# A change to a kernel

A Trainium2 kernel in Tile. Each change is traced through the code before it is run; then its result is given, and at the end why.

## The inputs

From the reference program:

~~~python
D_MODEL = 1024
BATCH = 1
SEQ = 2048
DEPTH = 1
CHUNK = 64
N_MIXERS = 2
N_POOL_LAYERS = (DEPTH + N_MIXERS - 1) // N_MIXERS
N_GLA_LAYERS = DEPTH // N_MIXERS
POOL_WIDTH = D_MODEL
POOL_WINDOWS = (2, 4, 8, 16)
POOL_GROUPS = len(POOL_WINDOWS)
POOL_GROUP_DIM = POOL_WIDTH // POOL_GROUPS
GLA_HEADS = 4
GLA_KEY_WIDTH = D_MODEL // 2
GLA_VALUE_WIDTH = D_MODEL
GLA_HEAD_K = GLA_KEY_WIDTH // GLA_HEADS
GLA_HEAD_V = GLA_VALUE_WIDTH // GLA_HEADS
GLA_GATE_RANK = 16
GLA_GATE_NORMALIZER = 16.0
GLA_IN_WIDTH = 2 * GLA_KEY_WIDTH + 2 * GLA_VALUE_WIDTH + GLA_GATE_RANK
RMS_EPS = 1e-6
GRID_W = 64
NA_W = D_MODEL // 2
NA_HEAD_DIM = 64
NA_HEADS = NA_W // NA_HEAD_DIM
NA_KH = 8
NA_KW = 16
ML_W = D_MODEL // 2
ML_HEADS = 4
ML_HEAD_DIM = ML_W // ML_HEADS
MIX_W = NA_W + ML_W
ML_CHUNK = 64
CONV_W = 5
EPS = 1e-6
IN_SPLITS = (NA_W,) * 4 + (ML_W,) * 5 + (ML_HEADS,) * 4
IN_W = 4 * NA_W + 5 * ML_W + 4 * ML_HEADS
_drawn_inputs = setup_inputs
def setup_inputs(seed=0):
    out = dict(first_inputs(seed))
    for name, value in second_inputs(seed + 1).items():
        if name != "x":
            out[name + "_2"] = value
    return out
def setup_inputs(seed=0):
    import zlib
    import numpy as np
    out = dict(_drawn_inputs(seed))
    spreads = {}
    factors = {'norm_w': 3.917,
     'pool_group_b': 5.295,
     'final_norm_w': 2.858,
     'b_ada_2': 4.042,
     'norm_w_2': 2.854,
     'conv_b_2': 64.0,
     'rpb_2': 8.0,
     'ml_norm_w_2': 3.64}
    for name, (base, spread) in spreads.items():
        noise = np.random.default_rng([zlib.crc32(name.encode()), seed]).standard_normal(out[name].shape)
        drawn = base * np.exp(spread * noise) if base else spread * noise
        out[name] = __import__('jax').numpy.asarray(drawn.astype(out[name].dtype))
    for name, factor in factors.items():
        out[name] = (out[name] * factor).astype(out[name].dtype)
    return out
~~~

## The kernel

This version passes the check below. Parts that the changes do not touch are left out, as marked.

~~~python
from contextlib import ExitStack, contextmanager
import numpy as np
import concourse.bass as bass
from concourse import mybir
F32 = mybir.dt.float32
F32R = mybir.dt.float32r
I32 = mybir.dt.int32
AF = mybir.ActivationFunctionType
ALU = mybir.AluOpType
PSUM = bass.MemoryType.PSUM
DRAM = bass.MemoryType.DRAM
T = 2048
D = 1024
HT = 1024
NEG = -1.0e30
EPS = 1e-6
EMC = 4.0 * float(np.sqrt(128.0))
V_NW, V_GB, V_PS, V_FW, V_NW2, V_FN2 = 0, 8, 16, 24, 32, 40
V_BADA = 48
V_BIN = 72
V_CW = 96
V_CB = 136
V_MLN = 144
NV = 148
C_ID, C_MF, C_MB = 0, 128, 256
NCST = 384
C_CORR, C_CM = 0, 64
NCS2 = C_CM + 80
CM_COLS = ([i * 128 for i in range(8)] + [1536 + i * 128 for i in range(4)]
           + [2048 + i * 128 for i in range(8)] + [4096 + i * 128 for i in range(4)])
CMQ, CMK, CMZ, CMM, CMY = 0, 4, 8, 12, 20
ORD = (6, 7, 4, 5, 2, 3, 0, 1)
ZO = (0, 1, 2, 3, 4, 5, 6, 7)
NA2 = [("c", CMK), ("c", CMQ), ("c", CMK + 1), ("c", CMQ + 1), ("c", CMK + 2), ("c", CMQ + 2), ("c", CMK + 3), ("c", CMQ + 3), ("t", 0), ("t", 1)]
ML2 = [("c", CMM), ("t", 3), ("t", 2)] + [("c", CMM + i) for i in range(1, 8)]
PRJ = NA2 + ML2 + [("t", 4), ("t", 5)]
NAO = [(2, 0), (3, 0), (2, 1), (3, 1), (2, 2), (3, 2), (2, 3), (3, 3), (1, 0), (1, 1), (1, 2), (1, 3)]
MLO = [x for m in range(8) for x in ((0, 7 + m), (1, m))] + [(0, 15), (1, 8)]
LATE = 10
VL = 8
YN = (2, 2, 3, 4, 4, 5, 5, 5)
KR0 = (0, 4, 12, 20)
NKR = (12, 16, 16, 12)
KC0 = (0, 8, 24, 40)
KCW = (24, 32, 32, 24)
CC = (0, 1, 1, 2)
CCW = (24, 32, 24)
def body(nc, tc, a, out):
    ctx = ExitStack()
    def pool(name, **k):
        return ctx.enter_context(tc.tile_pool(name=name, **k))
    cp = pool("const", bufs=1)
    wp = pool("wts", bufs=2)
    dp = pool("dram", bufs=1, space=DRAM)
    pacc = pool("pacc", bufs=2, space=PSUM)
    pps = pool("pps", bufs=1, space=PSUM)
    def acc():
        return pacc.tile([128, 512], F32, name="acc", tag="acc")
    @contextmanager
    def prio(base):
        old = tc.cur_priority
        tc.cur_priority = base
        yield
        tc.cur_priority = old
    def ps(tag="mn"):
        return pps.tile([128, 512], F32, name="ps", tag=tag, bufs={"ms": 1, "mn": 2, "ns": 1, "nt": 1, "no": 1}[tag])
    vec = cp.tile([128, NV], F32, name="vec")
    nc.sync.dma_start(vec, a["vec"])
    cst = cp.tile([128, NCST], F32, name="cst")
    ident = cst[:, C_ID:C_ID + 128]
    ones = cp.tile([128, 128], F32, name="ones")
    nc.vector.memset(ones, 1.0)
    qb = cp.tile([128, 4], F32, name="qb")
    nc.vector.tensor_scalar(out=qb, in0=vec[:, V_BIN:V_BIN + 4], scalar1=0.125, scalar2=None, op0=ALU.mult)
    def col(c, n=1):
        return vec[:, c:c + n]
    d_wp = [dp.tile([128, 8, 128], F32, name=f"d_wp{j}") for j in range(8)]
    d_h = [[dp.tile([128, HT], F32, name=f"d_h{n}_{x}") for x in range(2)] for n in range(8)]
    d_q = [dp.tile([128, 4, 2, 512], F32, name=f"d_q{i}") for i in range(4)]
    d_k = [dp.tile([2, 2, 64, T], F32, name=f"d_k{i}") for i in range(4)]
    d_z = [[dp.tile([128, HT], F32, name=f"d_z{i}_{x}") for x in range(2)] for i in range(8)]
    d_ml = dp.tile([8, 128, T], F32, name="d_ml")
    d_nv = dp.tile([T, 1024], F32, name="d_nv")
    d_mv = dp.tile([T, 512], F32, name="d_mv")
    d_mo = dp.tile([T, 512], F32, name="d_mo")
    d_r = [dp.tile([128, T], F32, name=f"d_r{i}") for i in range(4)]
    d_rm = [dp.tile([4, 128, HT], F32, name=f"d_rm{x}") for x in range(2)]
    d_h1 = [dp.tile([128, 512], F32, name=f"d_h1_{c}") for c in range(16)]
    d_u = dp.tile([128, 128], F32, name="d_u")
    d_f = [dp.tile([128, HT], F32, name=f"d_f{n}") for n in range(8)]
    d_h2 = [dp.tile([128, HT], F32, name=f"d_h2_{k}") for k in range(8)]
    d_dc = dp.tile([2, 128, 1], F32, name="d_dc")
    d_ti = [dp.tile([8, 16, 23, CCW[x]], F32, name=f"d_ti{x}") for x in range(3)]
    d_tf = [dp.tile([8, 16, 15, CCW[x]], F32, name=f"d_tf{x}") for x in range(3)]
    mod = cp.tile([128, 24], F32, name="mod")
    cs = cp.tile([128, 8], F32, name="cs")
    def split(hi, lo, src, scale=None):
        if scale is None:
            nc.scalar.copy(hi, src)
            nc.vector.tensor_tensor(out=lo, in0=src, in1=hi.bitcast(F32), op=ALU.subtract)
        else:
            nc.scalar.activation(out=hi, in_=src, func=AF.Copy, scale=scale)
            nc.vector.scalar_tensor_tensor(out=lo, in0=src, scalar=scale, in1=hi.bitcast(F32), op0=ALU.mult,
                                           op1=ALU.subtract)
    def load_w(src, width=128, kparts=8, scale=None):
        kp = 4 if width == 128 else 2
        pieces = []
        for k0 in range(0, kparts, kp):
            raw = wp.tile([128, 544], F32, name="wraw", tag="wraw", bufs=2)[:, 0:kp * width]
            nc.sync.dma_start(raw, src[:, k0 * width:(k0 + kp) * width])
            w = wp.tile([128, 2, 544], F32R, name="whl", tag="whl", bufs=4)
            split(w[:, 0, 0:kp * width], w[:, 1, 0:kp * width], raw, scale)
            pieces.append(w)
        return lambda x, k: pieces[k // kp][:, x, (k % kp) * width:(k % kp) * width + width]
    def proj_ko(w, xs, tag=None, ks=range(8)):
        ps_ = [ps(t) for t in tag] if tag else [acc(), acc()]
        for k in ks:
            for b in range(2):
                s = slice(b * 512, b * 512 + 512)
                nc.tensor.matmul(ps_[b], w(0, k), xs[k][:, 0, s], start=(k == ks[0]), stop=False)
                nc.tensor.matmul(ps_[b], w(0, k), xs[k][:, 1, s], start=False, stop=False)
                nc.tensor.matmul(ps_[b], w(1, k), xs[k][:, 0, s], start=False, stop=(k == ks[-1]))
        return [(ps_[b], slice(b * 512, b * 512 + 512)) for b in range(2)]
    def proj_cm(w, xs, tag=None):
        for b in range(2):
            p = ps(tag) if tag else acc()
            s = slice(b * 512, b * 512 + 512)
            for k in range(8):
                nc.tensor.matmul(p, w(0, k), xs[k][:, 0, s], start=(k == 0), stop=False)
                nc.tensor.matmul(p, w(0, k), xs[k][:, 1, s], start=False, stop=False)
                nc.tensor.matmul(p, w(1, k), xs[k][:, 0, s], start=False, stop=(k == 7))
            yield p, s
    def rsqrt(pool_, v, shape, tag, last=None):
        y = pool_.tile(shape, F32, name=tag + "y", tag=tag + "y")
        t = pool_.tile(shape, F32, name=tag + "t", tag=tag + "t")
        yi = y.bitcast(I32)
        nc.vector.tensor_scalar(out=yi, in0=v.bitcast(I32), scalar1=1, scalar2=None, op0=ALU.logical_shift_right)
        nc.vector.tensor_scalar(out=yi, in0=yi, scalar1=-1.0, scalar2=float(0x5F3759DF), op0=ALU.mult, op1=ALU.add)
        for it in range(3):
            nc.vector.scalar_tensor_tensor(out=t, in0=y, scalar=-0.5, in1=y, op0=ALU.mult, op1=ALU.mult)
            nc.vector.tensor_tensor(out=t, in0=t, in1=v, op=ALU.mult)
            nc.vector.scalar_tensor_tensor(out=last if (last is not None and it == 2) else y, in0=t, scalar=1.5,
                                           in1=y, op0=ALU.add, op1=ALU.mult)
        return y if last is None else last
    def token_sums(*sq, n=8, tag="mn"):
        p = ps(tag) if tag else acc()
        for b in range(n):
            for x, q in enumerate(sq):
                nc.tensor.matmul(p[:, b:b + 1], q[:, b * 128:b * 128 + 128], ones[:, 0:1], start=(x == 0),
                                 stop=(x == len(sq) - 1))
        return p[:, 0:n]
    def bcast(r, dst, n=8, tag="mn"):
        nc.vector.tensor_tensor(out=dst.rearrange("p (b t) -> p b t", t=128), in0=ident[:, None, :].to_broadcast([128, n, 128]),
                                in1=r[:, :, None].to_broadcast([128, n, 128]), op=ALU.mult)
        for b0 in range(0, n, 4):
            p = ps(tag) if tag else acc()
            for b in range(4):
                nc.tensor.matmul(p[:, b * 128:b * 128 + 128], ones, dst[:, (b0 + b) * 128:(b0 + b) * 128 + 128],
                                 start=True, stop=True)
            nc.scalar.copy(dst[:, b0 * 128:b0 * 128 + 512], p)
    def fold(g, upool, whole=False):
        us = []
        if whole:
            u = upool(F32)
            g_ = bigt(512)
            for c in range(2):
                nc.sync.dma_start(u[:, c], a["uT"][g * 2 + c])
                nc.sync.dma_start(g_[:, c * 256:c * 256 + 256], a["gw"][g * 2 + c])
            todo = [(u[:, c], g_[:, c * 256:c * 256 + 256]) for c in range(2)]
        else:
            for c in range(2):
                raw = bigt()
                nc.sync.dma_start(raw, a["uT"][g * 2 + c])
                u = upool()
                split(u[:, 0], u[:, 1], raw)
                us.append(u)
            raw = bigt(512)
            for c in range(2):
                nc.sync.dma_start(raw[:, c * 256:c * 256 + 256], a["gw"][g * 2 + c])
            gw = bigt().bitcast(F32R).rearrange("p (x c n) -> p x c n", x=2, c=2)
            split(gw[:, 0].rearrange("p c n -> p (c n)"), gw[:, 1].rearrange("p c n -> p (c n)"), raw)
            todo = [(us[c][:, x], gw[:, y, c]) for c in range(2) for x, y in ((0, 0), (0, 1), (1, 0))]
        st = [bigt().rearrange("p (k n) -> p k n", n=256) for _ in range(2)]
        for k2 in range(4):
            p = ps("mn")
            for kk in range(2):
                k = k2 * 2 + kk
# ... lines 188 to 194 left out
    def ada_start(ct):
        nc.sync.dma_start(ct, bass.AP(tensor=a["c"].tensor, offset=0, ap=[[0, 128], [1, D]]))
        nc.scalar.activation(out=ct, in_=ct, func=AF.Silu)
    def ada_rows(j, ct, w):
        nc.sync.dma_start(w, a["wada"][j])
        nc.vector.tensor_tensor_reduce(out=w, in0=w, in1=ct, scale=1.0, scalar=0.0, op0=ALU.mult,
                                       op1=ALU.add, accum_out=mod[:, j:j + 1])
    def ada_end():
        nc.vector.tensor_tensor(out=mod, in0=mod, in1=col(V_BADA, 24), op=ALU.add)
        nc.vector.scalar_tensor_tensor(out=cs, in0=mod[:, 8:16], scalar=1.0, in1=col(V_NW2, 8), op0=ALU.add, op1=ALU.mult)
        nc.vector.tensor_tensor(out=cs, in0=cs, in1=col(V_FW, 8), op=ALU.mult)
    def tables(x, tb, cs2):
        if True:
            W = CCW[x]
# ... lines 209 to 223 left out
    def act_tile(dt=F32R):
        return ap.tile([128, 2, HT], dt, name="act", tag="act")
    def bigt(n=HT):
        return big.tile([128, HT + 16], F32, name="big", tag="big")[:, 0:n]
    tc.cur_priority = 1000000
    r1c = [cp.tile([128, 8], F32, name=f"r1c{x}") for x in range(2)]
    rrc = [cp.tile([128, 8], F32, name=f"rrc{x}") for x in range(2)]
    def h2_half(hf, rrb=None):
        hs = []
        for k in range(8):
            x = act_tile()
            if hf == 1:
                h = x[:, 1].bitcast(F32)
                nc.sync.dma_start(h, d_h2[k])
                nc.scalar.copy(x[:, 0], h)
                (nc.gpsimd if k % 4 == 3 else nc.vector).tensor_tensor(out=x[:, 1], in0=h, in1=x[:, 0].bitcast(F32),
                                                                       op=ALU.subtract)
# ... lines 241 to 250 left out
            else:
                nc.scalar.activation(out=h, in_=h, func=AF.Identity, bias=sh)
                nc.scalar.copy(x[:, 0], h)
                nc.gpsimd.tensor_tensor(out=x[:, 1], in0=h, in1=x[:, 0].bitcast(F32), op=ALU.subtract)
            hs.append(x)
        return hs
    def h2_early(k, rrb):
        h = bigt()
        nc.sync.dma_start(h, d_h[k][1])
        nc.vector.scalar_tensor_tensor(out=h, in0=h, scalar=cs[:, k:k + 1], in1=rrb, op0=ALU.mult, op1=ALU.mult)
        nc.scalar.activation(out=h, in_=h, func=AF.Identity, bias=mod[:, k:k + 1])
        nc.sync.dma_start(d_h2[k], h)
    with tc.tile_pool(name="b1y", bufs=8) as yp, tc.tile_pool(name="b1", bufs=1) as bp:
        halo = bp.tile([128, 8, 16], F32, name="halo")
        nc.vector.memset(halo, 0.0)
        cs2 = bp.tile([128, NCS2], F32, name="cs2")
        def x_tiles(hf):
            xs = []
            sums = [bp.tile([128, HT], F32, name="ssq", tag="ssq"), bp.tile([128, HT], F32, name="ssq2", tag="sg")][:2 - hf]
            for k in range(8):
                x = act_tile()
                if hf == 0:
                    raw = yp.tile([128, 2, HT], F32, name="xraw", tag="y")
# ... lines 274 to 292 left out
        def x_norm(sums):
            p = token_sums(*sums)
            v = bp.tile([128, 8], F32, name="v8", tag="v8")
            nc.vector.tensor_scalar(out=v, in0=p, scalar1=1.0 / D, scalar2=EPS, op0=ALU.mult, op1=ALU.add)
            r = rsqrt(bp, v, [128, 8], "rs8")
            rbc = bp.tile([128, HT], F32, name="rbc", tag="rbc")
            bcast(r, rbc)
            return rbc
        def h_norm(hf, ss1, ss2):
            p = token_sums(ss1)
            v = bp.tile([128, 8], F32, name="v8", tag="v8")
# ... lines 304 to 307 left out
            v = bp.tile([128, 8], F32, name="v8", tag="v8")
# ... lines 309 to 313 left out
        def gate(hf, i, xs, rbc, pr=None):
            sg = bp.tile([128, HT], F32, name="sg", tag="sg" if hf == 1 or i % 2 == 0 else "ssq")
            for p, s in pr or proj_cm(load_w(a["wgate"][ORD[i]]), xs):
                nc.vector.tensor_tensor(out=sg[:, s], in0=p, in1=rbc[:, s], op=ALU.mult)
            nc.scalar.activation(out=sg, in_=sg, func=AF.Silu)
            return sg
        def pooled(hf, j, xs, rbc, sg):
            g = j // 2
            w = load_w(d_wp[j].rearrange("p a b -> p (a b)"))
            zt = bp.tile([128, 16 + HT], F32, name="zt", tag="zt", bufs=2)
# ... lines 324 to 330 left out
            for i in range(g + 1):
                c0 = 16 - (win - (2 << i))
                s = bp.tile([128, 16 + HT], F32, name="wsum", tag="wsum", bufs=2)
# ... lines 334 to 343 left out
            y = yp.tile([128, 2, HT], F32R, name="y", tag="y")
# ... lines 345 to 348 left out
        def h_chunk(hf, n, ys, ss1, ss2):
            xr = bp.tile([128, 16 + HT], F32, name="xr", tag="zt", bufs=2)[:, 0:HT]
            nc.sync.dma_start(xr, a["xT"][n][:, hf * HT:hf * HT + HT])
            w = load_w(a["wpo"][n])
            h = bp.tile([128, 16 + HT], F32, name="h", tag="wsum", bufs=2)[:, 0:HT]
            for p, s in proj_ko(w, ys, ks=ORD) if n == 0 else proj_cm(w, ys):
                nc.vector.tensor_tensor(out=h[:, s], in0=p, in1=xr[:, s], op=ALU.add)
            nc.sync.dma_start(d_h[n][hf], h)
# ... lines 357 to 362 left out
        def upool(dt=F32R):
            return yp.tile([128, 2, HT], dt, name="u", tag="y")
        p = ps("no")
        for _ in range(10):
            nc.tensor.matmul(p[:, 0:128], ones, ones, start=True, stop=True)
        w0 = load_w(a["wgate"][ORD[0]])
        xs, sums = x_tiles(0)
        nc.sync.dma_start(cst, a["cst"])
        nc.sync.dma_start(cs2, a["cst2"])
        pr0 = proj_ko(w0, xs, ("ns", "nt"))
        fold(3, upool, True)
        with prio(999000):
            rbc = x_norm(sums)
# ... lines 376 to 386 left out
        ss1 = bp.tile([128, HT], F32, name="ss1", tag="ss1")
        ss2 = bp.tile([128, HT], F32, name="ss2", tag="sg")
# ... lines 389 to 395 left out
        for i, j in enumerate(ORD):
            if i == 0:
                ct = bp.tile([128, HT], F32, name="ct", tag="ssq")
# ... lines 399 to 406 left out
        rrb = bp.tile([128, HT], F32, name="rrb", tag="sg")
        bcast(rrc[0], rrb)
        ss1 = bp.tile([128, HT], F32, name="ss1", tag="ss1")
        ss2 = bp.tile([128, HT], F32, name="ss2", tag="rbc")
# ... lines 411 to 416 left out
    def hrt(n=HT):
        return hrp.tile([128, HT], F32, name="hr", tag="hr")[:, 0:n]
    mix = ExitStack()
    one = mix.enter_context(tc.tile_pool(name="one", bufs=1, side="right"))
    mlp = mix.enter_context(tc.tile_pool(name="ml", bufs=2, side="right"))
    nam = ExitStack()
    nap1 = nam.enter_context(tc.tile_pool(name="na", bufs=2))
    carry = one.tile([128, 8, 4], F32, name="carry")
    nc.vector.memset(carry, 0.0)
    gt = one.tile([128, 2, 128], F32, name="gt")
    nc.gpsimd.memset(gt, 0.0)
    def cm_chunk(hf, hs, i, proj=proj_cm):
        b = col(V_BIN + i)
        pr = proj(load_w(a["wcm"][i], scale=0.125 if i < CMK else None), hs)
        t0 = hf * HT
        if i < CMZ:
            parts = [bigt().bitcast(F32R) for _ in range(2)]
# ... lines 434 to 449 left out
            for x in range(2):
# ... lines 451 to 453 left out
                else:
                    nc.sync.dma_start(d_k[i - CMK][:, x, :, t0:t0 + HT], t)
        elif i < CMM or i >= CMY:
            j = i - CMZ if i < CMM else 4 + i - CMY
            if hf == 1:
                r = hrt()
                nc.sync.dma_start(r, d_r[j][:, t0:t0 + HT] if j < 4 else d_rm[hf][j - 4])
            st = hrt() if hf == 1 and j == ZO[-1] else bigt()
            th = bigt()
# ... lines 463 to 472 left out
        else:
# ... lines 474 to 494 left out
            nc.vector.scalar_tensor_tensor(out=y, in0=u[:, 0:no], scalar=1.0, in1=y, op0=ALU.add, op1=ALU.mult)
            t0 = 0 if hf == 0 else HT - 2
            nc.sync.dma_start(d_ml[j][:, t0:t0 + no], y)
    TMOFF = (0, 256, 512, 768, 1040, 1296)
    def tm_chunk(hf, hs, i):
        wd = 272 if i == 3 else 256
        ws = [load_w(a[f"wtm{i}"][kh], wd, 4) for kh in range(2)]
        bb = one.tile([128, 272], F32, name="btm", tag="btm", bufs=1)
        nc.sync.dma_start(bb[:, 0:wd], bass.AP(tensor=a["btm"].tensor, offset=TMOFF[i], ap=[[0, 128], [1, wd]]))
        for tb2 in range(4):
# ... lines 505 to 522 left out
            for u in range(2):
                p = pu[u]
                if i == 3:
                    nc.vector.tensor_tensor(out=st[:, u], in0=p[:, 0:256], in1=bb[:, 0:256], op=ALU.add)
                    c = hf * 8 + tb2 * 2 + u
                    for dr in range(2):
# ... lines 529 to 534 left out
                        nc.vector.tensor_tensor(out=dst, in0=src, in1=bs, op=ALU.add)
            t0 = hf * HT + tb2 * 256
            if i < 2:
                sp = bigt().bitcast(F32R).rearrange("p (u h x c) -> p (u h) x c", u=2, h=4, x=2)
                sv = st.rearrange("p u (h c) -> p (u h) c", h=4)
                nc.scalar.copy(sp[:, :, 0], sv)
                nc.vector.tensor_tensor(out=sp[:, :, 1], in0=sv, in1=sp[:, :, 0].bitcast(F32), op=ALU.subtract)
                nc.sync.dma_start(d_nv[t0:t0 + 256, i * 512:i * 512 + 512].rearrange("(u p) c -> p u c", p=128),
                                  sp.bitcast(F32).rearrange("p (u h) x c -> p u (h x c)", u=2))
                continue
            if i >= 4:
                nc.scalar.activation(out=st, in_=st, func=AF.Tanh, scale=0.5)
            d = (d_nv, d_mv, d_mo)[i // 2]
            nc.sync.dma_start(d[t0:t0 + 256, (i % 2) * 256:(i % 2) * 256 + 256].rearrange("(u p) c -> p u c", p=128), st)
    def na_pair(rb, hp, nap, nb, stag):
        nr = NKR[rb]
# ... lines 551 to 554 left out
        for hh in range(2):
            kt = nap.tile([128, 1024], F32, name="kt", tag="kt", bufs=nb["kt"])
            src = d_k[hp][hh].rearrange("x c t -> (x c) t")
            nc.sync.dma_start(kt[:, 0:nk], src[:, kr0 * 64:kr0 * 64 + nk])
            kt = kt.bitcast(F32R)
            qt = nap.tile([128, 2, 4, 8, 16], F32, name="qt", tag="qt", bufs=nb["qt"])
            src = d_q[hp][hh * 64:hh * 64 + 64, rb]
            nc.sync.dma_start(qt.rearrange("p x b r c -> p (x b r c)"),
                              bass.AP(tensor=src.tensor, offset=src.offset, ap=[[0, 2], [4096, 64], [1, 1024]]))
            qt = qt.bitcast(F32R)
            kts.append(kt)
            qs.append(qt)
        ot = nap.tile([128, 8, 64], F32, name="ot", tag="ot", bufs=1)
        for cb in range(4):
            W = KCW[cb]
# ... lines 570 to 572 left out
            vt = nap.tile([128, 4, 256], F32, name="vt", tag="vt", bufs=nb["vt"])
# ... lines 574 to 578 left out
            if cb % 2 == 0:
                o = ps("no")
            for hh in range(2):
                h = 2 * hp + hh
                bt = nap.tile([128, 512], F32, name="bt", tag="bt", bufs=nb["bt"])
# ... lines 584 to 587 left out
                else:
# ... lines 589 to 594 left out
                    nc.sync.dma_start(bt[e1:e1 + 64, k0 * W:(k0 + 8) * W], src)
                kt, qt = kts[hh], qs[hh]
                s = ps(stag)
                kv = kt[:, 0:nk].rearrange("p (r c) -> p r c", c=64)[:, :, KC0[cb]:KC0[cb] + W]
                for x in range(2):
                    nc.tensor.matmul(s[:, 0:n], qt[:, x, cb].rearrange("p a b -> p (a b)"), kv,
                                     start=(x == 0), stop=(x == 1))
                pt = bt
                sm = nap.tile([128, 4], F32, name="sm", tag="sm", bufs=4)
# ... lines 604 to 608 left out
                nc.gpsimd.tensor_scalar(out=pt[:, 0:n], in0=pt[:, 0:n], scalar1=sm[:, 3:4], scalar2=0.0,
                                        op0=ALU.mult, op1=ALU.add)
                tp = ps("nt")
                tr = nap.tile([128, 512], F32, name="tr", tag="tr", bufs=1)
                tt = nap.tile([128, 2, 4, 128], F32R, name="tt", tag="tt", bufs=nb["tt"])
                for g in range(ng):
                    nc.tensor.transpose(tp[0:kk, g * 128:g * 128 + 128], pt[:, g * kk:g * kk + kk], ident)
                tr = tr[0:kk, 0:ng * 128]
                hi, lo = [tt[0:kk, x, 0:ng].rearrange("p a b -> p (a b)") for x in range(2)]
                nc.scalar.copy(tr, tp[0:kk, 0:ng * 128])
                nc.vector.tensor_copy(hi, tr)
                nc.gpsimd.tensor_tensor(out=lo, in0=tr, in1=hi.bitcast(F32), op=ALU.subtract)
# ... lines 621 to 624 left out
                                     start=(i == 0), stop=(i == 2 * ng - 1))
            if cb % 2 == 1:
                for hh in range(2):
                    for b_ in range(2):
                        ov, ow = [bass.AP(tensor=t.tensor, offset=t.offset + 127, ap=[list(t.ap[0]), [-16, 8], [-1, 16]])
                                  for t in (o[x:x + 64, hh * 256 + b_ * 128:hh * 256 + b_ * 128 + 128] for x in (0, 64))]
                        od = ot[hh * 64:hh * 64 + 64, :, cb * 16 - 16 + b_ * 16:cb * 16 + b_ * 16]
                        nc.scalar.copy(od, ow)
                        nc.vector.tensor_tensor(out=od, in0=ov, in1=od, op=ALU.add)
        nc.sync.dma_start(d_r[hp][:, rb * 512:rb * 512 + 512], ot.rearrange("p a b -> p (a b)"))
    cols = [one.tile([128, 128], F32, name=f"gcol{i}") for i in range(3)]
    dec = one.tile([128, 2, 128], F32, name="dec")
    Cst = [one.tile([128, 4, 129], F32, name=f"C{dr}") for dr in range(2)]
    v1 = [one.tile([128, 4, 129], F32, name=f"v1_{dr}") for dr in range(2)]
    for dr in range(2):
        nc.gpsimd.memset(v1[dr][:, :, 128:129], 1.0)
        nc.gpsimd.memset(Cst[dr], 0.0)
    def ml_gates():
        if True:
            room = [mlp.tile([128, HT], F32, name="mlg", tag=t, bufs=2) for t in ("mqk", "ui", "ui")]
            used = [0]
            def t_(n, w=128, p_=128):
                k, o = divmod(used[0], HT)
                if o + w > HT:
                    k, o = k + 1, 0
                used[0] = k * HT + o + w
                return room[k][0:p_, o:o + w]
            ig, fg = t_("ig"), t_("fg")
            for x, dst in ((0, ig), (1, fg)):
                p = ps("mn")
                nc.tensor.transpose(p[:, 0:128], gt[:, x], ident)
                nc.vector.tensor_copy(dst[0:64], p[0:64, 0:128])
                rv = p[64:128, 0:128]
                rv = bass.AP(tensor=rv.tensor, offset=rv.offset + 127, ap=[list(rv.ap[0]), [-1, 128]])
                nc.vector.tensor_copy(dst[64:128], rv)
            ab = t_("ab")
            nc.vector.scalar_tensor_tensor(out=ab, in0=fg, scalar=-1.0, in1=fg, op0=ALU.mult, op1=ALU.max)
            nc.scalar.activation(out=ab, in_=ab, func=AF.Exp, scale=-1.0)
            nc.scalar.activation(out=ab, in_=ab, func=AF.Ln, bias=1.0)
            nc.vector.scalar_tensor_tensor(out=fg, in0=fg, scalar=0.0, in1=ab, op0=ALU.min, op1=ALU.subtract)
            b = t_("b")
            nc.vector.tensor_tensor_scan(out=b, data0=ones, data1=fg, initial=0.0, op0=ALU.mult, op1=ALU.add)
            g = t_("g")
            nc.vector.tensor_tensor(out=g, in0=ig, in1=b, op=ALU.subtract)
            cm = t_("cm")
            nc.vector.tensor_tensor_scan(out=cm, data0=g, data1=g, initial=3 * NEG, op0=ALU.max, op1=ALU.max)
            pr = ps("mn")
            nc.tensor.matmul(pr[0:1, 0:128], cm[:, 127:128], ident, start=True, stop=True)
            nc.tensor.matmul(pr[0:1, 128:256], b[:, 127:128], ident, start=True, stop=True)
            row = t_("row", 256, 1)
            nc.vector.tensor_copy(row, pr[0:1, 0:256])
            mrow = t_("mrow", 8 * 17, 1)
            nc.vector.memset(mrow, 0.0)
            for x in range(8):
                nc.vector.tensor_tensor_scan(out=mrow[:, x * 17 + 1:x * 17 + 17], data0=row[:, x * 16:x * 16 + 16],
                                             data1=row[:, 128 + x * 16:128 + x * 16 + 16], initial=0.0,
                                             op0=ALU.max, op1=ALU.add)
            mp = t_("mp", 128, 1)
            nc.vector.tensor_copy(mp.rearrange("p (x c) -> p x c", c=16),
                                  mrow.rearrange("p (x c) -> p x c", c=17)[:, :, 0:16])
            pm = ps("mn")
            nc.tensor.matmul(pm[:, 0:1], mp, ones[0:1, 0:1], start=True, stop=True)
            mc = t_("mc", 4)
            nc.vector.tensor_copy(mc[:, 0:1], pm[:, 0:1])
            u = t_("u")
            nc.vector.tensor_scalar(out=u, in0=cm, scalar1=mc[:, 0:1], scalar2=None, op0=ALU.max)
            nc.vector.tensor_scalar(out=mc[:, 1:2], in0=u[:, 127:128], scalar1=-1.0, scalar2=None, op0=ALU.mult)
            nc.scalar.activation(out=mc[:, 2:3], in_=mc[:, 0:1], func=AF.Exp, bias=mc[:, 1:2])
            def rev(ap_):
                return bass.AP(tensor=ap_.tensor, offset=ap_.offset + 127, ap=[list(ap_.ap[0]), [-1, 128]])
            def nat(dst, fn):
                fn(dst[0:64], lambda t: t[0:64])
                fn(rev(dst[64:128]), lambda t: t[64:128])
            nu, q_ = t_("nu"), [t_("qg"), t_("qw"), t_("qe")]
            nat(nu, lambda d, s: nc.vector.tensor_scalar(out=d, in0=s(u), scalar1=-1.0, scalar2=None, op0=ALU.mult))
            nat(q_[0], lambda d, s: nc.vector.tensor_copy(d, s(g)))
            nat(q_[1], lambda d, s: nc.scalar.activation(out=d, in_=s(g), func=AF.Exp, bias=s(mc)[:, 1:2]))
            nc.vector.tensor_tensor(out=b, in0=b, in1=u, op=ALU.add)
            nat(q_[2], lambda d, s: nc.scalar.activation(out=d, in_=s(b), func=AF.Exp, scale=-1.0))
            nc.vector.tensor_scalar(out=q_[2], in0=q_[2], scalar1=EMC, scalar2=None, op0=ALU.mult)
            for x in range(3):
                p = ps("mn")
                nc.tensor.transpose(p[:, 0:128], q_[x], ident)
                nc.vector.tensor_copy(cols[x], p[:, 0:128])
            nc.sync.dma_start(d_u, nu)
            nc.sync.dma_start(d_dc[0], mc[:, 2:3])
            nc.sync.dma_start(d_dc[1], mc[:, 0:1])
            nc.sync.dma_start(dec, bass.AP(tensor=d_dc[:].tensor, offset=d_dc[:].offset, ap=[[0, 128], [1, 256]]))
    seen = set()
    def ml_step(dr, c, i, late=False):
        t0 = c * 128
        def rid(h):
            return dr * 64 + h * 16 + i
        qk = mlp.tile([128, 8, 128], F32, name="mqk", tag="mqk", bufs=2)
        nc.sync.dma_start(qk, d_ml[:, :, t0:t0 + 128].rearrange("j p t -> p j t"))
        q, k = qk[:, 0:4], qk[:, 4:8]
        v = v1[i % 2] if dr == 1 and i > VL else v1[dr]
        nc.sync.dma_start(v[:, :, 0:128], d_mv[t0:t0 + 128].rearrange("p (h e) -> p h e", h=4))
        ui = mlp.tile([128, 2, 4, 128], F32, name="ui", tag="ui", bufs=2)
        ub, ib = ui[:, 0], ui[:, 1]
        nc.sync.dma_start(ub, bass.AP(tensor=d_u[:].tensor, offset=d_u[:].offset + rid(0) * 128,
                                      ap=[[0, 128], [16 * 128, 4], [1, 128]]))
        mk = cst[:, C_MF:C_MF + 128] if dr == 0 else cst[:, C_MB:C_MB + 128]
        for h in range(4):
            nc.scalar.activation(out=ib[:, h], in_=ub[:, h], func=AF.Exp, bias=dec[:, 1, rid(h):rid(h) + 1])
        nc.gpsimd.tensor_tensor(out=ib, in0=q, in1=ib, op=ALU.mult)
        nc.gpsimd.tensor_tensor(out=ub, in0=ub, in1=mk[:, None, :].to_broadcast([128, 4, 128]), op=ALU.add)
        for h in range(4):
            nc.scalar.activation(out=ub[:, h], in_=ub[:, h], func=AF.Exp, bias=cols[0][:, rid(h):rid(h) + 1])
        s = ps("ns" if late else "ms")
        kt = ps("nt" if late else "ms")
        for h in range(4):
            nc.tensor.matmul(s[:, h * 128:h * 128 + 128], k[:, h], q[:, h], start=True, stop=True)
        for h in range(4):
            nc.tensor.transpose(kt[:, h * 128:h * 128 + 128], k[:, h], ident)
        pp = ub
        nc.vector.tensor_tensor(out=pp, in0=s.rearrange("p (h t) -> p h t", h=4), in1=ub, op=ALU.mult)
        ks = mlp.tile([128, 4, 128], F32, name="ks", tag="ks", bufs=2)
        nc.scalar.copy(ks.rearrange("p a b -> p (a b)"), kt)
        wv = mlp.tile([128, 4, 129], F32, name="wv", tag="wv", bufs=2)
        for h in range(4):
            nc.gpsimd.tensor_scalar(out=wv[:, h], in0=v[:, h], scalar1=cols[1][:, rid(h):rid(h) + 1], scalar2=0.0,
                                    op0=ALU.mult, op1=ALU.add)
        nm = [ps("mn"), ps("mn")]
        for h in range(4):
            o = nm[h // 2][:, (h % 2) * 129:(h % 2) * 129 + 129]
            nc.tensor.matmul(o, pp[:, h], v[:, h], start=True, stop=False)
            nc.tensor.matmul(o, ib[:, h], Cst[dr][:, h], start=False, stop=True)
        if i < 15:
            for hp in range(2):
                up = ps(("no", "ns")[hp] if late else "mn")
                for hh in range(2):
                    h = 2 * hp + hh
                    o = up[:, hh * 129:hh * 129 + 129]
                    nc.tensor.matmul(o, ks[:, h], wv[:, h], start=True, stop=True)
                for hh in range(2):
                    h = 2 * hp + hh
                    nc.vector.scalar_tensor_tensor(out=Cst[dr][:, h], in0=Cst[dr][:, h],
                                                   scalar=dec[:, 0, rid(h):rid(h) + 1], in1=up[:, hh * 129:hh * 129 + 129],
                                                   op0=ALU.mult, op1=ALU.add)
        d2 = mlp.tile([128, 4], F32, name="d2", tag="d2", bufs=2)
        for hp in range(2):
            nc.scalar.activation(out=d2[:, 2 * hp:2 * hp + 2],
                                 in_=nm[hp][:, 0:258].rearrange("p (h e) -> p h e", e=129)[:, :, 128], func=AF.Abs)
        em = cols[2][:, rid(0):rid(3) + 1]
        em = bass.AP(tensor=em.tensor, offset=em.offset, ap=[list(em.ap[0]), [16, 4]])
        nc.vector.tensor_tensor(out=d2, in0=d2, in1=em, op=ALU.max)
        nc.vector.reciprocal(d2, d2)
        hs = mlp.tile([128, 512], F32, name="hs", tag="hs", bufs=3)
        first = c not in seen
        seen.add(c)
        if not first:
            nc.sync.dma_start(hs, d_h1[c])
        for h in range(4):
            o = nm[h // 2][:, (h % 2) * 129:(h % 2) * 129 + 128]
            hv = slice(h * 128, h * 128 + 128)
            if first:
                nc.scalar.activation(out=hs[:, hv], in_=o, func=AF.Copy, scale=d2[:, h:h + 1])
            else:
                nc.vector.scalar_tensor_tensor(out=hs[:, hv], in0=o, scalar=d2[:, h:h + 1], in1=hs[:, hv],
                                               op0=ALU.mult, op1=ALU.add)
        if first:
            nc.sync.dma_start(d_h1[c], hs)
            return None
        return lambda: ml_finish(c, hs)
    def ml_finish(c, hs):
        t0 = c * 128
        og = mlp.tile([128, 512], F32, name="og", tag="og", bufs=2)
        nc.sync.dma_start(og, d_mo[t0:t0 + 128])
        nc.vector.scalar_tensor_tensor(out=hs, in0=og, scalar=1.0, in1=hs, op0=ALU.add, op1=ALU.mult)
        mv = one.tile([128, 4, 2], F32, name="mv", tag="mv", bufs=2)
        hv = hs.rearrange("p (h e) -> p h e", e=128)
        for x in range(4):
            stt = one.tile([128, 6], F32, name="bst", tag="bst", bufs=4)
            nc.vector.bn_stats(out=stt, in_=hv[:, x])
            nc.vector.bn_aggr(out=mv[:, x], in_=stt)
        vr = one.tile([128, 4], F32, name="vr", tag="vr", bufs=2)
        nc.vector.tensor_scalar(out=vr, in0=mv[:, :, 1], scalar1=0.25, scalar2=EPS, op0=ALU.mult, op1=ALU.add)
        r = rsqrt(one, vr, [128, 4], "lnr")
        mr = one.tile([128, 4], F32, name="mr", tag="mr", bufs=2)
        nc.vector.scalar_tensor_tensor(out=mr, in0=mv[:, :, 0], scalar=-1.0, in1=r, op0=ALU.mult, op1=ALU.mult)
        for x in range(4):
            nc.scalar.activation(out=hv[:, x], in_=hv[:, x], func=AF.Identity, scale=r[:, x:x + 1], bias=mr[:, x:x + 1])
        p = ps("ms")
        for x in range(4):
            nc.tensor.transpose(p[:, x * 128:x * 128 + 128], hv[:, x], ident)
        nc.scalar.copy(og, p)
        nc.sync.dma_start(d_rm[c // 8][:, :, t0 % HT:t0 % HT + 128].rearrange("h e t -> e h t"),
                          og.rearrange("p (h t) -> p h t", h=4))
    def y_half1(last):
        ys = {}
        for k in ZO:
            y = act_tile()
            raw = last
            if k != ZO[-1]:
                raw = y[:, 1].bitcast(F32)
                nc.sync.dma_start(raw, d_z[k][1])
            f = 1.0 if k < 4 else 0.25
            nc.scalar.activation(out=y[:, 0], in_=raw, func=AF.Copy, scale=f)
            nc.vector.scalar_tensor_tensor(out=y[:, 1], in0=raw, scalar=f, in1=y[:, 0].bitcast(F32),
                                           op0=ALU.mult, op1=ALU.subtract)
            ys[k] = y
        return ys
    def y_tile0(k, y):
        z, r = y[:, 0].bitcast(F32), y[:, 1].bitcast(F32)
        nc.sync.dma_start(r, d_r[k][:, 0:HT] if k < 4 else d_rm[0][k - 4])
        nc.sync.dma_start(z, d_z[k][0])
        sc = 0.5 if k < 4 else col(V_MLN + k - 4)
        f = 1.0 if k < 4 else 0.25
        p = yrt()
        nc.vector.scalar_tensor_tensor(out=p, in0=r, scalar=sc, in1=z, op0=ALU.mult, op1=ALU.mult)
        nc.scalar.activation(out=y[:, 0], in_=p, func=AF.Copy, scale=f)
        nc.vector.scalar_tensor_tensor(out=y[:, 1], in0=p, scalar=f, in1=y[:, 0].bitcast(F32), op0=ALU.mult,
                                       op1=ALU.subtract)
    def out_half(hf, ys, then):
        r1b = bigt()
        bcast(r1c[hf], r1b, tag=None)
        ss = bigt()
        for n in range(8):
            f = hrt()
            nc.sync.dma_start(f, d_h[n][hf])
            nc.vector.scalar_tensor_tensor(out=f, in0=f, scalar=col(V_FW + n), in1=r1b, op0=ALU.mult, op1=ALU.mult)
            w = load_w(a["wout"][n])
            for p, s in proj_ko(w, ys, ks=ZO) if n == 0 else proj_cm(w, ys):
                nc.vector.scalar_tensor_tensor(out=f[:, s], in0=p, scalar=mod[:, 16 + n:17 + n], in1=f[:, s],
                                               op0=ALU.mult, op1=ALU.add)
            then(n, f)
            nc.sync.dma_start(d_f[n], f)
            if n == 0:
                nc.scalar.activation(out=ss, in_=f, func=AF.Square)
            else:
                nc.scalar.activation(out=f, in_=f, func=AF.Square)
                nc.gpsimd.tensor_tensor(out=ss, in0=ss, in1=f, op=ALU.add)
        return ss
    def out_norm(hf, ss, at):
        p = token_sums(ss)
        v = yrp.tile([128, 8], F32, name="fv8", tag="fv8", bufs=1)
        nc.vector.tensor_scalar(out=v, in0=p, scalar1=1.0 / D, scalar2=EPS, op0=ALU.mult, op1=ALU.add)
        r = rsqrt(yrp, v, [128, 8], "frs")
        rb_ = bigt()
        bcast(r, rb_)
        for n in range(8):
            with prio(at[n]):
                f = yrt()
                nc.sync.dma_start(f, d_f[n])
# ... lines 870 to 874 left out
        at = []
# ... lines 876 to 896 left out
    def block_norm(hf, b, sums, fin, at=None):
        s = slice(b * 512, b * 512 + 512)
        p = token_sums(*sums, n=4)
        v = yrp.tile([128, 4], F32, name="bv4", tag="bv4", bufs=1)
# ... lines 901 to 904 left out
        for n in range(8):
# ... lines 906 to 909 left out
            nc.sync.dma_start(out[n][:, hf * HT + b * 512:hf * HT + b * 512 + 512], f)
    def p2_ml(hf, hs, first):
        for i in range(CMM, CMY):
            cm_chunk(hf, hs, i, proj_ko if first and i == CMM else proj_cm)
            if i == CMM:
                tm_chunk(hf, hs, 3)
                tm_chunk(hf, hs, 2)
    def p2_na(hf, hs, hps, first=False):
        for hp in hps:
            cm_chunk(hf, hs, CMK + hp, proj_ko if first and hp == 0 else proj_cm)
            cm_chunk(hf, hs, CMQ + hp)
        tm_chunk(hf, hs, hps[0] // 2)
    def p2_o(hf, hs):
        tm_chunk(hf, hs, 4)
        tm_chunk(hf, hs, 5)
    def p2_z(hf, hs):
        for j in ZO:
            if hf == 0:
                h2_early(j, rrb)
            r = cm_chunk(hf, hs, CMZ + j if j < 4 else CMY + j - 4, proj_ko if j == ZO[-1] else proj_cm)
        return r
    nb1 = dict(kt=3, qt=2, vt=2, bt=4, tt=2)
    def na(base, pairs):
        with prio(base):
            for rb, hp in pairs:
                na_pair(rb, hp, nap1, nb1, "ns")
    late = []
    def ml(base, steps):
        with prio(base):
            for dr, i in steps:
                f = ml_step(dr, i if dr == 0 else 15 - i, i, dr == 1 and i >= LATE)
                if late:
                    late.pop()()
                if f:
                    late.append(f)
    with prio(2000000):
        p2_ml(0, hs0, True)
    with prio(1840000):
        rrb = hrt()
# ... lines 949 to 951 left out
    ml(1900000, [(0, i) for i in range(7)])
# ... lines 953 to 974 left out
    ml(2500000, [(1, i) for i in range(9, 16)])
    with prio(2550000):
        late.pop()()
    nam.close()
    y2a = pool("y2a", bufs=5)
# ... lines 980 to 982 left out
    def yrt(n=HT):
        return yrp.tile([128, HT], F32, name="yr", tag="yr")[:, 0:n]
    ys0 = [(y2a if k < 5 else y2b).tile([128, 2, HT], F32R, name="y2", tag="y2") for k in range(8)]
    def y0_part(n, f):
        for k in range(8):
            if YN[k] == n:
                nc.scalar.copy(ys0[k][:, :, 0], f[:, 0:2])
                y_tile0(k, ys0[k])
    with prio(3700000):
# ... lines 992 to 1000 left out
        sums, at = out_block(0, 0, ys0, r1b, ft)
# ... lines 1002 to 1004 left out
        sums1, at = out_block(0, 1, ys0, r1b, ft)
# ... lines 1006 to 1010 left out
def lay(inp):
# ... lines 1012 to 1015 left out
    W = f("pool_in_w")[0]
# ... lines 1017 to 1061 left out
def kernel(**inputs):
    import concourse.bacc as _bacc
    import concourse.tile as _tile
    from concourse.bass_utils import run_bass_kernel_spmd as _run
    nc = _bacc.Bacc("TRN2", target_bir_lowering=False, num_devices=1)
    arrays = lay(inputs)
    a = {k: nc.dram_tensor(k, v.shape, F32, kind="ExternalInput").ap() for k, v in arrays.items()}
    out = nc.dram_tensor("outT", (8, 128, T), F32, kind="ExternalOutput").ap()
    with _tile.TileContext(nc, schedule_with_timeline_sim=True) as tc:
        body(nc, tc, a, out)
    r = _run(nc, [arrays], core_ids=[0])
    return np.ascontiguousarray(np.asarray(r.results[0]["outT"]).reshape(D, T).T)[None]
~~~

## The check

Each version is built for the chip and then run in the instruction-level simulator with its race detector on. The run must end, and the outputs must be finite and agree with the reference within bounds. A version can fail by a data race, a semaphore race, a deadlock, NaN or inf, wrong values, a read of memory that it has not written, or a refusal by the build. The simulator fills memory that was never written with NaN and refuses most reads of bytes that still belong to an earlier tile. Tile gives a tile its slot at its first write; tiles of one tag take their slots in the order in which the code first writes them, while other ready work may be reordered; a deadlock over slots is found when the kernel is built.

## Change 1, to the kernel above

~~~diff
--- before.py
+++ after.py
@@ -86,6 +86,8 @@
     d_r = [dp.tile([128, T], F32, name=f"d_r{i}") for i in range(4)]
     d_rm = [dp.tile([4, 128, HT], F32, name=f"d_rm{x}") for x in range(2)]
     d_h1 = [dp.tile([128, 512], F32, name=f"d_h1_{c}") for c in range(16)]
+    d_sc = [dp.tile([128, 512], F32, name=f"d_sc{c}") for c in range(16)]
+    d_kt = [dp.tile([128, 512], F32, name=f"d_kt{c}") for c in range(16)]
     d_u = dp.tile([128, 128], F32, name="d_u")
     d_f = [dp.tile([128, HT], F32, name=f"d_f{n}") for n in range(8)]
     d_h2 = [dp.tile([128, HT], F32, name=f"d_h2_{k}") for k in range(8)]
@@ -716,8 +718,17 @@
         def rid(h):
             return dr * 64 + h * 16 + i
         qk = mlp.tile([128, 8, 128], F32, name="mqk", tag="mqk", bufs=2)
-        nc.sync.dma_start(qk, d_ml[:, :, t0:t0 + 128].rearrange("j p t -> p j t"))
         q, k = qk[:, 0:4], qk[:, 4:8]
+        ks = mlp.tile([128, 4, 128], F32, name="ks", tag="ks", bufs=2)
+        first = c not in seen
+        seen.add(c)
+        if first:
+            nc.sync.dma_start(qk, d_ml[:, :, t0:t0 + 128].rearrange("j p t -> p j t"))
+        else:
+            nc.sync.dma_start(q, d_ml[0:4, :, t0:t0 + 128].rearrange("j p t -> p j t"))
+            nc.sync.dma_start(k.rearrange("p a b -> p (a b)"), d_sc[c])
+            if i < 15:
+                nc.sync.dma_start(ks.rearrange("p a b -> p (a b)"), d_kt[c])
         v = v1[i % 2] if dr == 1 and i > VL else v1[dr]
         nc.sync.dma_start(v[:, :, 0:128], d_mv[t0:t0 + 128].rearrange("p (h e) -> p h e", h=4))
         ui = mlp.tile([128, 2, 4, 128], F32, name="ui", tag="ui", bufs=2)
@@ -731,16 +742,19 @@
         nc.gpsimd.tensor_tensor(out=ub, in0=ub, in1=mk[:, None, :].to_broadcast([128, 4, 128]), op=ALU.add)
         for h in range(4):
             nc.scalar.activation(out=ub[:, h], in_=ub[:, h], func=AF.Exp, bias=cols[0][:, rid(h):rid(h) + 1])
-        s = ps("ns" if late else "ms")
-        kt = ps("nt" if late else "ms")
-        for h in range(4):
-            nc.tensor.matmul(s[:, h * 128:h * 128 + 128], k[:, h], q[:, h], start=True, stop=True)
-        for h in range(4):
-            nc.tensor.transpose(kt[:, h * 128:h * 128 + 128], k[:, h], ident)
+        if first:
+            kt = ps("ms")
+            for h in range(4):
+                nc.tensor.transpose(kt[:, h * 128:h * 128 + 128], k[:, h], ident)
+            nc.scalar.copy(ks.rearrange("p a b -> p (a b)"), kt)
+            s = ps("ms")
+            for h in range(4):
+                nc.tensor.matmul(s[:, h * 128:h * 128 + 128], k[:, h], q[:, h], start=True, stop=True)
+            nc.scalar.copy(k.rearrange("p a b -> p (a b)"), s)
+            nc.sync.dma_start(d_sc[c], k.rearrange("p a b -> p (a b)"))
+            nc.sync.dma_start(d_kt[c], ks.rearrange("p a b -> p (a b)"))
         pp = ub
-        nc.vector.tensor_tensor(out=pp, in0=s.rearrange("p (h t) -> p h t", h=4), in1=ub, op=ALU.mult)
-        ks = mlp.tile([128, 4, 128], F32, name="ks", tag="ks", bufs=2)
-        nc.scalar.copy(ks.rearrange("p a b -> p (a b)"), kt)
+        nc.vector.tensor_tensor(out=pp, in0=k, in1=ub, op=ALU.mult)
         wv = mlp.tile([128, 4, 129], F32, name="wv", tag="wv", bufs=2)
         for h in range(4):
             nc.gpsimd.tensor_scalar(out=wv[:, h], in0=v[:, h], scalar1=cols[1][:, rid(h):rid(h) + 1], scalar2=0.0,
@@ -771,8 +785,6 @@
         nc.vector.tensor_tensor(out=d2, in0=d2, in1=em, op=ALU.max)
         nc.vector.reciprocal(d2, d2)
         hs = mlp.tile([128, 512], F32, name="hs", tag="hs", bufs=3)
-        first = c not in seen
-        seen.add(c)
         if not first:
             nc.sync.dma_start(hs, d_h1[c])
         for h in range(4):
~~~

### Trace

1. The hunks in order.
 - Pool `dp`: two lists of 16 DRAM tiles, `d_sc` and `d_kt`, each [128, 512] F32.
 - Head of `ml_step`: `ks` (tag "ks", bufs 2), `first` and `seen` move up. A first visit loads all of `qk`. A later visit loads `q` from `d_ml[0:4]`, the `k` half from `d_sc[c]`, and `ks` from `d_kt[c]` if `i < 15`.
 - Middle: on a first visit only, transposes go to `kt` (tag "ms"), are copied to `ks`, then scores go to `s` (tag "ms"), are copied over `k`, and two stores follow. The "ns"/"nt" choice for late steps goes.
 - `pp` now takes `k` from SBUF in place of `s` from PSUM; the old `ks` allocation and copy go.
 - The old `first`/`seen` lines after the `hs` allocation go.

2. Does a cached score fit the second direction? The old line is `nc.tensor.matmul(s[:, h * 128:h * 128 + 128], k[:, h], q[:, h], ...)`, with `k` and `q` taken from `d_ml` at `t0 = c * 128`. Neither `dr` nor `i` enters. The direction appears only in `mk`, `rid(h)`, `cols`, `dec` and `Cst[dr]`, all applied outside `s`. The forward visit of chunk 3 (i = 3) and the backward one (dr = 1, i = 12, c = 3) thus want the same 128x512 scores. The same holds for the transposed keys: the weighting by `cols[1]` sits in `wv`, not in `ks`.

3. Is each cached tile written before it is read? `first` is decided at trace time by `c not in seen`, and `seen.add(c)` follows at once. Printed calls: `ml(1900000, [(0, i) for i in range(7)])` visits c = 0 to 6 as first visits and stores `d_sc[0..6]` and `d_kt[0..6]`. The last call, dr = 1 with i = 9 to 15, visits c = 6 down to 0, all later visits. The middle calls are left out, but the set makes the first traced visit of any c the writer, whatever the order. The stores are unconditional under `first`, so even a first visit with i = 15 would store `ks`. Tile tracks RAW through the DRAM tiles by traced order, so a lower `prio` base on a reader cannot overtake the store.

4. Could `d_ml` be incomplete at a first visit? The half-0 write of `d_ml` starts at 0 and the half-1 write at `HT - 2` = 1022. Chunk 6 ends at 895, so the seven printed early steps stay below 1022. Chunk 7 (896 to 1023) is visited in left-out calls, whose position the diff does not alter; the first visit reads the very bytes it read before, at the same point. The second visit reads rows 0 to 3 of `d_ml` as before.

5. Does overwriting `k` destroy something still needed? Order on a first visit: four transposes read `k`; four matmuls read `k` and `q`; then `nc.scalar.copy(k..., s)`. This is a WAR from TensorE to ScalarE plus a RAW through `s`; Tile emits the waits. Afterwards `k` is read only by the `d_sc` store and by `pp`. No later line uses `k` as keys: the state update reads `ks`, and `ib` uses `q`. The copy and the later `pp` read are ordered by RAW on `qk`. The two DMAs of a later visit write disjoint halves, columns 0:512 and 512:1024 of the slot, and together cover it.

6. Which `ks` bytes are read with `i == 15`? On a later visit with i = 15 `ks` is never filled. Its only remaining reader is `nc.tensor.matmul(o, ks[:, h], wv[:, h], ...)` under `if i < 15:`, so nothing reads it. Does a tile without any access trouble the builder? In `ml_gates`, `room` has three tiles. Offsets: six of 128 plus `row` 256 fill 1024 of room 0; then 136 + 128 + 4 + 128 + 128 + 384 = 908 in room 1. Room 2 is never touched, and that kernel builds. The doubt ends there.

7. PSUM tags. "ms" has one slot. A first visit writes `kt`, then `s`; `s` gets the slot after the `ks` copy has read `kt`, and frees it after the copy into `k`. Must the `ks` copy wait on something behind it? It needs a "ks" slot, freed by the step two before: its update matmuls and its `d_kt` store. Those need only "mn" (or "no"/"ns") slots of that earlier step, whose `nm` tiles are released by its own `hs` lines. `ml_finish` takes "ms" too, but traced after the step's `kt` and `s`, and its inputs come from an earlier step. All waits point backwards in traced order.

8. Early allocation of `ks`: a later visit may fill the slot by DMA before `ui` is taken. Steps n and n+1 hold the two "ks" slots; n+2 waits for n's matmuls. Each tag is granted in code order, so step n never waits on n+1 for "mqk", "ui" or "wv". No cycle forms. Dropping "ns" and "nt" for `s` and `kt` in late steps only removes claims against `na_pair`.

9. Are late steps ever first visits? Late means dr = 1 and i >= 10, c <= 5, already seen by the forward steps 0 to 6. So no late step needs score PSUM at all.

10. Operand legality and values. `k.rearrange("p a b -> p (a b)")` is 512 contiguous fp32, matching the [128, 512] DRAM tile and one 2 KiB bank. ScalarE reads fp32 PSUM and writes SBUF. The Trainium skill's PSUM page lets VectorE take at most one PSUM tensor; `pp` now takes none. Its two SBUF inputs both start at partition 0, so the VectorE page's two-quadrant hazard does not arise. The in-place output `ub` has the same access pattern as its input. fp32 goes through the copy and the DRAM trip, so nothing is rounded to a narrower type.

11. A DMA that reads what an earlier DMA wrote: the Trainium skill's DMA page says one queue does not order this; a completion semaphore does. Tile supplies one for `d_sc[c]` through the tile's dependency, the same mechanism that orders `d_h1[c]` store and reload. SBUF use is unchanged; DRAM grows by 32 tiles of 256 KiB, 8 MiB against gigabytes.

12. Weighing: no step found a fault. The riskiest new access is the reload of `d_sc[c]` into the `k` half, closed by `if first:` with `nc.sync.dma_start(d_sc[c], ...)` traced earlier for the same c. The overwrite of `k` is closed by the transposes and matmuls that come before it. What remains is the left-out call order, which the `seen` set makes immaterial. The forecast is a pass.

Verdict before the run: it passes the check (chance of passing: 92 in 100).

### Result

The version passed the check.

## Why change 1 passed

A near version deadlocked:

~~~text
DeadlockException: Deadlock detected!
Tile ui_5674 (needed by I-5675, InstDMACopy from kernel.py::736) is waiting for a slot of tag 'ui' (without tag= or offset=, a tile's tag is its name) of pool 'ml' (bufs=2); all of that tag's slots are held by ui_5540, ui_5607.
Tile mqk_5670 (needed by I-5672, InstDMACopy from kernel.py::726) is waiting for a slot of tag 'mqk' (without tag= or offset=, a tile's tag is its name) of pool 'ml' (bufs=2); all of that tag's slots are held by mqk_5536, mqk_5603.
Tile ps_5553 (needed by I-5558, InstMatmult from kernel.py::751) is waiting for a slot of tag 'ms' of pool 'pps' (bufs=1); all of that tag's slots are held by ps_5552.
[cut]
~~~

From that version to this one:

~~~diff
--- before.py
+++ after.py
@@ -744,12 +744,12 @@
             nc.scalar.activation(out=ub[:, h], in_=ub[:, h], func=AF.Exp, bias=cols[0][:, rid(h):rid(h) + 1])
         if first:
-            s = ps("ms")
             kt = ps("ms")
             for h in range(4):
+                nc.tensor.transpose(kt[:, h * 128:h * 128 + 128], k[:, h], ident)
+            nc.scalar.copy(ks.rearrange("p a b -> p (a b)"), kt)
+            s = ps("ms")
+            for h in range(4):
                 nc.tensor.matmul(s[:, h * 128:h * 128 + 128], k[:, h], q[:, h], start=True, stop=True)
-            for h in range(4):
-                nc.tensor.transpose(kt[:, h * 128:h * 128 + 128], k[:, h], ident)
             nc.scalar.copy(k.rearrange("p a b -> p (a b)"), s)
-            nc.scalar.copy(ks.rearrange("p a b -> p (a b)"), kt)
             nc.sync.dma_start(d_sc[c], k.rearrange("p a b -> p (a b)"))
             nc.sync.dma_start(d_kt[c], ks.rearrange("p a b -> p (a b)"))
~~~

The weak place is the single "ms" slot shared by `kt` and `s`, together with reusing `k` as the destination of the scores. Printed order: transposes of `k` into `kt`, `nc.scalar.copy(ks..., kt)`, matmuls of `k` and `q` into `s`, then `nc.scalar.copy(k..., s)`. The copy out of `kt` overwrites nothing that a later instruction of the pair reads, so `kt` is released and `s` gets the slot. By the time `k` is overwritten, both its readers are ahead of the copy.

The near version traced `s` first. Its transposes needed the slot that `s` held. `s` could be released only after `nc.scalar.copy(k..., s)`, and that copy had to wait for the transposes, because they read `k` and were traced before it. That is a cycle. The message fits: `ps_5553`, needed by I-5558 (InstMatmult), waits for "ms", held by `ps_5552`. These are `kt` and `s`: by the header of the second diff, line 751 of the near version is the transpose into `kt`, and `s` is the tile allocated just before it. The waits for "ui" and "mqk" are steps piling up behind it.

The kernel before the change also put both in "ms" with `s` first, outside late steps. There `s` was read by `pp`, which writes `ub`, so its release needed nothing from `kt`.

The deciding rule comes from the code's dependences and Tile's slots, as the message shows.

The trace in hindsight. Step 7 decided it: `s` gets the slot "after the `ks` copy has read `kt`", so the waits between these two tiles point backwards. Step 5 lists the write-after-read on `k`. The two were kept apart: the trace never says that the overwrite of `k` makes the order of `kt` and `s` decisive, which the near version's message shows. Recounted: 908 columns in room 1 and an untouched room 2 in `ml_gates`, 8 MiB of new DRAM, c <= 5 for late steps; all hold. One sentence of step 7 is false: not all waits point backwards in traced order. In a step that is not late, the two `nm` tiles hold both "mn" slots, so `up` waits for the `hs` lines, which are traced after it; no cycle forms, because those lines need nothing from `up`. Step 2's "only" is also too narrow, since `dr` chooses the buffer of `v` as well, which does not touch the scores. The pass settles the doubts about the unfilled `ks` at i = 15 and about the left-out `ml` calls for this build and simulator. Nothing was run on a chip.

To carry over. When a change writes a result from a one-slot PSUM tag back over its own input, check that every other reader of that input that needs the same slot is traced, and its tile evacuated, before that result takes the slot.
